# A change to a kernel

A Trainium2 kernel in Tile. Each change is traced through the code before it is run; then its result is given, and at the end why.

## The inputs

From the reference program:

~~~python
D_MODEL = 1024
BATCH = 1
SEQ = 2048
DEPTH = 1
DEC_BATCH = 8
DEC_SEQ = 4
PAST_LEN = 16384
PAGE_SIZE = 128
D_MIX = D_MODEL
GLA_HEADS = 4
GLA_DV = (D_MIX // 2) // GLA_HEADS
GLA_DK = GLA_DV // 2
GLA_KW = GLA_HEADS * GLA_DK
GLA_VW = GLA_HEADS * GLA_DV
GLA_GATE_RANK = 16
GLA_GATE_TAU = 16.0
SSD_INNER = D_MIX - GLA_VW
SSD_HEAD_DIM = 64
SSD_HEADS = SSD_INNER // SSD_HEAD_DIM
SSD_GROUPS = 2
SSD_STATE = 128
SSD_CONV = 4
SSD_CONV_CH = SSD_INNER + 2 * SSD_GROUPS * SSD_STATE
CHUNK = 64
MEM_LEN = 256
XA_HEADS = 4
XA_HEAD_DIM = D_MODEL // XA_HEADS
D_FF = -(-8 * D_MODEL // (3 * 256)) * 256
IN_SIZES = (GLA_KW, GLA_KW, GLA_VW, GLA_VW, GLA_GATE_RANK, SSD_INNER, SSD_CONV_CH, SSD_HEADS)
IN_COLS = sum(IN_SIZES)
EPS = 1e-6
kernel_name = 'hymba_gla_ssd_xmem_step'
~~~

The reference program's inputs, by name, type and shape:

~~~text
x_prompt: float32 [1, 2048, 1024]
x_sample: float32 [8, 4, 1024]
mem_prompt: float32 [1, 256, 1024]
state_gla: float32 [1, 8, 4, 64, 128]
state_ssm: float32 [1, 8, 8, 64, 128]
state_conv: float32 [1, 8, 3, 1024]
cache_mem_k: float32 [1, 8, 256, 4, 256]
cache_mem_v: float32 [1, 8, 256, 4, 256]
ln_mix_pre: float32 [1, 1024]
ln_mix_post: float32 [1, 1024]
w_in: float32 [1, 1024, 3096]
gla_gate_w2: float32 [1, 16, 256]
gla_gate_b: float32 [1, 256]
gla_norm_w: float32 [1, 128]
ssd_conv_w: float32 [1, 4, 1024]
ssd_conv_b: float32 [1, 1024]
ssd_dt_bias: float32 [1, 8]
ssd_A_log: float32 [1, 8]
ssd_D: float32 [1, 8]
ssd_norm_w: float32 [1, 512]
w_out: float32 [1, 1024, 1024]
ln_xa_pre: float32 [1, 1024]
ln_xa_post: float32 [1, 1024]
mem_norm_w: float32 [1, 1024]
w_xq: float32 [1, 1024, 1024]
w_xk: float32 [1, 1024, 1024]
w_xv: float32 [1, 1024, 1024]
w_xo: float32 [1, 1024, 1024]
ln_ffn_pre: float32 [1, 1024]
ln_ffn_post: float32 [1, 1024]
w_gate: float32 [1, 1024, 2816]
w_up: float32 [1, 1024, 2816]
w_down: float32 [1, 2816, 1024]
~~~

## The kernel

This version passes the check below. Parts that the changes do not touch are left out, as marked.

~~~python
from collections import deque
from contextlib import ExitStack
import numpy as np
import concourse.bass as bass
import concourse.tile as tile
from concourse import mybir
from concourse._compat import with_exitstack
from concourse.masks import make_identity
F32 = mybir.dt.float32
F32R = mybir.dt.float32r
I32 = mybir.dt.int32
AF = mybir.ActivationFunctionType
ALU = mybir.AluOpType
PSUM = bass.MemoryType.PSUM
P = 128
D = 1024
KT = D // P
BT = 512
CH = 128
NS = 32
NR = 8
FF = 2816
FT = FF // P
EPS = 1e-6
MEM = 256
AHEAD = 50
COLS = dict(gmix=KT, gxa=KT, gff=KT, gmem=KT, gate_b=2, glaw=1, convw=32, convb=8, dtb=8, alog=8, D=4, ssd_w=4)
def f(ap):
    return ap.bitcast(F32)
@with_exitstack
def hymba_kernel(ctx: ExitStack, tc: tile.TileContext, a: dict, o: dict, dbg: dict | None = None):
# ... lines 32 to 34 left out
    NB = seq // BT
    NCH = BT // CH
    const = ctx.enter_context(tc.tile_pool(name="const", bufs=1))
    sctx = ctx.enter_context(ExitStack())
    samp = sctx.enter_context(tc.tile_pool(name="samp", bufs=1, side="right"))
    wp = ctx.enter_context(tc.tile_pool(name="wp", bufs=2))
    small = ctx.enter_context(tc.tile_pool(name="small", bufs=4))
    acc = ctx.enter_context(tc.tile_pool(name="acc", bufs=4, space=PSUM))
    mx = ctx.enter_context(tc.tile_pool(name="mx", bufs=4, space=PSUM))
    def mxt():
        return mx.tile([P, 512], F32, name="mx")
    def acct():
        return acc.tile([P, 512], F32, name="acc")
    side, back = deque(), deque()
    def step(q):
        while q:
            try:
                next(q[0])
                return
            except StopIteration:
                q.popleft()
    def drain(q):
        while q:
            step(q)
    mixT = tc.dram_tile([P, 8, seq], F32, name="mixT")
    def cload(name, shape, src, eng=None):
        t = const.tile(shape, F32, name=name)
        (eng or nc.scalar).dma_start(out=t, in_=src)
        return t
    ident = const.tile([P, P], F32, name="ident")
    make_identity(nc, ident)
    ones = const.tile([P, P], F32, name="ones")
    nc.vector.memset(ones, 1.0)
    onesr = const.tile([P, P], F32R, name="onesr")
    nc.vector.memset(f(onesr), 1.0)
    epst = const.tile([P, 1], F32, name="epst")
    nc.vector.memset(epst, EPS)
    nhalf = const.tile([P, 8], F32, name="nhalf")
# ... lines 73 to 78 left out
    gmix, gxa, gff, gmem, gate_b, glaw, convb, dtb, alog, Dw, ssdw = (
        cv[n] for n in ("gmix", "gxa", "gff", "gmem", "gate_b", "glaw", "convb", "dtb", "alog", "D", "ssd_w"))
    convw = cv["convw"].rearrange("p (i j) -> p i j", j=4)
    last = [None]
    def wload(src, pieces=1, pool=None):
        raw = wp.tile([P, 1024], F32, name="wraw", bufs=3)
        nc.sync.dma_start(out=raw, in_=src)
        hi = (pool or wp).tile([P, 1024], F32R, name="whi")
        lo = (pool or wp).tile([P, 1024], F32R, name="wlo")
        w = 1024 // pieces
        with tc.high_priority(offset=AHEAD):
            for c in range(pieces):
                cs = slice(c * w, (c + 1) * w)
                last[0] = nc.scalar.activation(hi[:, cs], raw[:, cs], AF.Copy)
                nc.vector.tensor_tensor(lo[:, cs], raw[:, cs], f(hi)[:, cs], op=ALU.subtract)
        return raw, hi, lo
    def three(ps, wh, wl, ah, al, start, stop):
        nc.tensor.matmul(ps, lhsT=wh, rhs=ah, start=start, stop=False)
        nc.tensor.matmul(ps, lhsT=wh, rhs=al, start=False, stop=False)
        nc.tensor.matmul(ps, lhsT=wl, rhs=ah, start=False, stop=stop)
    def rstd_of(ss, n, width, rows=P, cols=1):
        ms = small.tile([P, 8], F32, name="ms")
        nc.vector.tensor_scalar(ms[:rows, :cols], ss, 1.0 / width, EPS, op0=ALU.mult, op1=ALU.add)
        rs = small.tile([P, 8], F32, name=n)
        nc.gpsimd.tensor_tensor(out=rs[:rows, :cols], in0=ms[:rows, :cols], in1=nhalf[:rows, :cols], op=ALU.pow)
        return rs
    def fold(dst, ps):
        nc.vector.tensor_copy(dst, ps[0:32])
        for g in range(1, 4):
            nc.vector.tensor_tensor(dst, ps[32 * g:32 * g + 32], dst, op=ALU.add)
    def softplus(out, ps, pl, rows, n):
        w = 8 * n
        x = pl.tile([P, 32], F32, name="spx")[:rows, :w]
        nc.vector.tensor_tensor(x.rearrange("p (c h) -> p c h", h=8), ps.rearrange("p (c h) -> p c h", h=8),
                                dtb[:rows].unsqueeze(1).broadcast_to([rows, n, 8]), op=ALU.add)
        e = pl.tile([P, 32], F32, name="spe")[:rows, :w]
        nc.scalar.activation(e, x, AF.Abs)
        nc.scalar.activation(e, e, AF.Exp, scale=-1.0)
        s = pl.tile([P, 32], F32, name="sps")[:rows, :w]
# ... lines 118 to 121 left out
        p = pl.tile([P, 32], F32, name="spp")[:rows, :w]
# ... lines 123 to 128 left out
    def logsig(out, pss, pl, w):
        t = pl.tile([P, 2, w], F32, name="lsg", bufs=1)
        for j, ps in enumerate(pss):
            nc.scalar.activation(t[:, j], ps[:, 0:w], AF.Abs, bias=gate_b[:, j:j + 1])
            nc.vector.tensor_scalar(out[:, j], ps[:, 0:w], gate_b[:, j:j + 1], 0.0, op0=ALU.add, op1=ALU.min)
        nc.scalar.activation(t, t, AF.Exp, scale=-1.0)
        nc.scalar.activation(t, t, AF.Ln, bias=1.0)
        nc.vector.tensor_tensor(out, out, t, op=ALU.subtract)
    s_xbc = samp.tile([P, 8, NR, 7], F32, name="s_xbc")
    s_z = samp.tile([P, 4, NS], F32, name="s_z")
    s_g = samp.tile([P, 4, NS], F32, name="s_g")
    s_q = samp.tile([P, 2, NS], F32, name="s_q")
    s_k = samp.tile([P, 2, NS], F32, name="s_k")
    s_sp = samp.tile([40, NS], F32, name="s_sp")
    s_v = samp.tile([NS, 512], F32, name="s_v")
    lctx = ExitStack()
    pa1 = lctx.enter_context(tc.tile_pool(name="pa1", bufs=1, reuse_waits="tile"))
    lpool = {}
    def left_pool(name):
        lpool[name] = lctx.enter_context(tc.tile_pool(name=name, bufs=1, reuse_waits="tile"))
    actx = ExitStack()
    def right_pool(name):
        return actx.enter_context(tc.tile_pool(name=name, bufs=1, side="right", reuse_waits="tile"))
# ... lines 152 to 154 left out
    def tables(name):
        tc.keep_in_program_order(nc.scalar.preload_act_table_set(name))
    xst, rbs = {}, {}
    def tokens(b):
        has_s = b == 0
        T = BT + (NS if has_s else 0)
        rb = pa1.tile([P, T], F32, name="rb")
        rcol = None
        if has_s:
            xt = pa1.tile([P, D], F32, name="xt")
            nc.scalar.dma_start(out=xt[:NS], in_=a["xs"])
            sss = small.tile([P, 8], F32, name="ss")
            nc.scalar.activation(xt[:NS], xt[:NS], AF.Square, accum_out=sss[:NS, 0:1])
            rss = rstd_of(sss[:NS, 0:1], "rs", D, rows=NS)
            dg = pa1.tile([P, P], F32, name="dg", bufs=2)
# ... lines 170 to 173 left out
            rcol = pa1.tile([P, 8], F32, name="rcol")
            nc.vector.tensor_copy(rcol[:NS, 4:5], rss[:NS, 0:1])
        ss = small.tile([P, 8], F32, name="ss")
        for i in range(4):
            if has_s:
                xt = pa.tile([P, D], F32, name=("E", "M", "lsg", "R")[i])
            else:
                xt = pa1.tile([P, D], F32, name="xt")
# ... lines 182 to 187 left out
        for i in range(4):
            dg = pa1.tile([P, P], F32, name="dg", bufs=2)
# ... lines 190 to 193 left out
    def activations(b):
        has_s = b == 0
        T = BT + (NS if has_s else 0)
        xh, xl = [], []
        sx = None
        if has_s:
            sx = pa1.tile([P, 8, NS], F32, name="sx")
# ... lines 201 to 203 left out
        if has_s:
            for c in range(4):
                t = pa.tile([P, 4, BT], F32, name=("z", "bd")[c // 2]) if c % 2 == 0 else t
# ... lines 207 to 209 left out
        for kt in range(KT):
            h = pa1.tile([P, T], F32R, name=f"xh{kt}")
            l = pa1.tile([P, T], F32R, name=f"xl{kt}")
# ... lines 213 to 218 left out
            else:
                xr = pa1.tile([P, T], F32, name="xr", bufs=2)
# ... lines 221 to 233 left out
    ahead = const.tile([P, 8], F32, name="ahead")
    nc.scalar.activation(ahead, alog, AF.Exp)
    nc.vector.tensor_scalar(ahead, ahead, -1.0, None, op0=ALU.mult)
    triu = const.tile([P, P], F32, name="triu")
    nc.gpsimd.affine_select(out=triu, in_=ones, pattern=[[1, P]], compare_op=ALU.is_ge, fill=0.0, base=0, channel_multiplier=-1)
    maski = const.tile([P, P], I32, name="maski")
    nc.vector.tensor_copy(maski, triu)
    carry = pstate.tile([P, 8, 3], F32, name="carry")
    nc.vector.memset(carry, 0.0)
    Sg = pstate.tile([P, 2, P], F32, name="Sg")
    nc.vector.memset(Sg, 0.0)
    Ss = pstate.tile([P, 512], F32, name="Ss")
    nc.vector.memset(Ss, 0.0)
    sel = pstate.tile([P, 4, 32], F32R, name="sel")
    nc.vector.memset(f(sel), 0.0)
    bsel = pstate.tile([64, 4, P], F32R, name="bsel")
# ... lines 250 to 253 left out
    bmask = pstate.tile([16, 8], F32, name="bmask")
    nc.vector.tensor_tensor(bmask, ident[:16, 0:8], ident[:16, 8:16], op=ALU.add)
    rmask = pstate.tile([P, BT], F32, name="rmask")
# ... lines 257 to 259 left out
    wqk = tc.dram_tile([2, 4, P, 2, 512], F32, name="wqk")
    wvo = tc.dram_tile([2, 4, P, 2, 512], F32, name="wvo")
    def memory():
      with ExitStack() as mctx:
        pm = mctx.enter_context(tc.tile_pool(name="pm", bufs=1, side="right"))
        def mt_(shape, name, dt=F32, bufs=1):
            return pm.tile(shape, dt, name=name, bufs=bufs)
# ... lines 267 to 269 left out
        def load(q):
            r = mt_([P, 2, MEM], "memr", bufs=2)
            nc.scalar.dma_start(out=r, in_=a["memT"][q * 2 * P:(q + 1) * 2 * P].rearrange("(k p) m -> p k m", p=P))
            raws.append(r)
        def parts(q):
            r = raws[q]
            for k in range(2):
                kt = 2 * q + k
                nc.scalar.activation(mh[:, kt], r[:, k], AF.Copy, scale=gmem[:, kt:kt + 1])
                nc.vector.scalar_tensor_tensor(ml[:, kt], r[:, k], gmem[:, kt:kt + 1], f(mh)[:, kt], op0=ALU.mult, op1=ALU.subtract)
# ... lines 280 to 305 left out
        def mload(src):
            count[0] += 1
            return wload(src, 2, None if count[0] % 2 else pm)
        def features(unit, out, u, hi, lo):
            _, wh, wl = mload(unit)
            ps = acct()
            for kt in range(KT):
                k0 = kt * P
                three(ps[:, 0:MEM], wh[:, k0:k0 + P], wl[:, k0:k0 + P], mh[:, kt], ml[:, kt], kt == 0, kt == KT - 1)
            raw = mt_([P, MEM], "kraw", bufs=2)
            nc.vector.tensor_tensor(raw, ps[:, 0:MEM], rbm, op=ALU.mult)
            nc.scalar.activation(hi[:, u % 2], raw, AF.Copy)
            nc.vector.tensor_tensor(lo[:, u % 2], raw, f(hi)[:, u % 2], op=ALU.subtract)
            nc.gpsimd.dma_start(out=out[u * P:(u + 1) * P], in_=raw)
# ... lines 320 to 332 left out
        def fold_vo(n, h, Vh, Vl):
            pss = [acct() for _ in range(2)]
            _, wh, wl = mload(a["w_xo"][n, h])
            for mt in range(2):
                for d in range(2):
                    ms = slice(mt * P, (mt + 1) * P)
                    three(pss[mt], Vh[:, d, ms], Vl[:, d, ms], wh[:, d * 512:(d + 1) * 512], wl[:, d * 512:(d + 1) * 512], d == 0, d == 1)
            for mt in range(2):
                t = mt_([P, 512], "fold", bufs=2)
                nc.scalar.copy(t, pss[mt])
                nc.gpsimd.dma_start(out=wvo[n, h][:, mt], in_=t)
# ... lines 344 to 358 left out
    def block(b):
        has_s = b == 0
        T = BT + (NS if has_s else 0)
        segs = [(0, 272), (272, 544)] if has_s else [(0, 512)]
        xh, xl, sx = xst.pop(b)
        rb, rcol = rbs.pop(b)
        def beside():
            step(side)
            for _ in range(3):
                step(back)
        def pieces(pss):
            if has_s:
                return [(pss[0][:, 0:272], 0, 272, False), (pss[1][:, 0:240], 272, 512, False), (pss[1][:, 240:272], 0, 32, True)]
            return [(pss[0], 0, 512, False)]
        def fm(u):
            _, wh, wl = w_first.pop() if w_first else wload(a["w_in_fm"][u])
            pss = [mxt() if has_s and u == 2 else acct() for _ in segs]
            for kt in range(KT):
                k0 = kt * P
                for si, (n0, n1) in enumerate(segs):
                    three(pss[si][:, :n1 - n0], wh[:, k0:k0 + P], wl[:, k0:k0 + P], xh[kt][:, n0:n1], xl[kt][:, n0:n1],
                          kt == 0, kt == KT - 1)
                if kt == 3 and u > 2:
                    step(back)
            return pieces(pss)
        def fm_narrow(u):
            raw = wp.tile([P, 1024], F32, name="wraw", bufs=3)
            nc.sync.dma_start(out=raw, in_=a["w_in_fm"][u])
            both = wp.tile([P, 1024], F32R, name="whi")
# ... lines 388 to 397 left out
        def keep(dst, pp, lo, hi, of_s):
            if has_s:
                r = rb[:, BT:T] if of_s else rb[:, lo:hi]
                if len(dst.shape) == 3:
                    pp, r = (t.rearrange("p (r t) -> p r t", t=4) for t in (pp, r))
                nc.vector.tensor_tensor(dst, pp, r, op=ALU.mult)
            else:
                nc.scalar.copy(dst, pp)
        xc_ = pa.tile([P, 8, BT], F32, name="xc")
        xc = [xc_[:, i] for i in range(8)]
        for i in range(8):
            pre = pa.tile([P, 3 + BT], F32, name="pre", bufs=2)
# ... lines 410 to 419 left out
        sp = pa.tile([40, BT], F32, name="sp")
# ... lines 421 to 431 left out
        dt = pa.tile([P, 32], F32, name="dt")
        lcl = pa.tile([P, 64], F32, name="lcl")
        lc, ll = lcl[:, 0:32], lcl[:, 32:64]
        wl_ = pa.tile([P, 64], F32, name="wl_")
        wdec, ell = wl_[:, 0:32], wl_[:, 32:64]
        lcT = pa.tile([16, BT], F32, name="lcT")
        def decays():
# ... lines 439 to 442 left out
            dA = pa.tile([P, 32], F32, name="dA")
# ... lines 444 to 453 left out
            hl = pa.tile([P, NCH, 16], F32R, name="hl")
# ... lines 455 to 463 left out
        em = pa.tile([P, 2, NCH], F32, name="em")
        el = pa.tile([P, 2, NCH], F32, name="el")
        ebl = pa.tile([P, 2, NCH], F32, name="ebl")
        bb = pa.tile([P, 4, BT], F32, name="bd")
# ... lines 468 to 490 left out
        z_ = pa.tile([P, 4, BT], F32, name="z")
# ... lines 492 to 497 left out
        if has_s:
            drain(back)
            late["pa2"] = right_pool("pa2")
            for i in range(2):
                am = late["pa2"].tile([P, 4, P], F32, name=f"attm{i}")
# ... lines 503 to 505 left out
        gt = pa2.tile([P, 4, BT], F32, name="gt")
# ... lines 507 to 514 left out
        def ssd_first(c):
            cs = slice(c * CH, (c + 1) * CH)
            R = pa.tile([16, 8, CH], F32R, name="R")
            nc.gpsimd.tensor_tensor(out=R, in0=lcT[:, cs].unsqueeze(1).broadcast_to([16, 8, CH]),
                                    in1=bmask.unsqueeze(2).broadcast_to([16, 8, CH]), op=ALU.mult)
            E = pa.tile([P, 8, CH], F32, name="E")
            M = pa.tile([P, 8, CH], F32, name="M")
# ... lines 522 to 524 left out
            xdt = pa.tile([P, 512], F32, name="xdt")
            nc.vector.tensor_tensor(v3(xdt), v3(px), dt[:, c * 8:(c + 1) * 8].unsqueeze(2).broadcast_to([P, 8, 64]), op=ALU.mult)
            xw = pa.tile([P, 512], F32, name="xw")
# ... lines 528 to 531 left out
            Bt = pa.tile([P, 256], F32, name="Bt")
# ... lines 533 to 536 left out
            cbm = pa.tile([P, 2, CH], F32, name="cbm")
# ... lines 538 to 553 left out
        def ssd_second(c, E, M, xdt, xw, Bt):
# ... lines 555 to 561 left out
            for j in range(4):
                yt = pa.tile([P, CH], F32, name="yt", bufs=2)
# ... lines 564 to 570 left out
        def chunks(first, second):
            t = first(0)
            yield
            for c in range(NCH):
                second(c, *t)
                if c + 1 < NCH:
                    t = first(c + 1)
                yield
# ... lines 579 to 581 left out
        q = pa2.tile([P, 2, BT], F32, name="q")
        k = pa2.tile([P, 2, BT], F32, name="k")
# ... lines 584 to 603 left out
        v = [pa2.tile([P, 512], F32, name=f"v{i}") for i in range(4)]
# ... lines 605 to 632 left out
        osq_ = pa.tile([P, 4, BT], F32, name="bd")
        osq = [osq_[:, i] for i in range(4)]
        def gla_first(c):
# ... lines 636 to 648 left out
            kt_ = pa2.tile([P, 256], F32, name="kt_")
            nc.scalar.copy(kt_, pk[:, 0:256])
            return am, kt_
        def gla_second(c, am, kt_):
            cs = slice(c * CH, (c + 1) * CH)
            Sp = pa2.tile([P, 2, P], F32, name="Sp")
# ... lines 655 to 681 left out
    def normed(tiles, sqs, groups, first, width, gains, b):
        pa2 = late["pa2"]
        def squares(i):
            if sqs is None:
                sq = pa2.tile([P, BT], F32, name="ysq", bufs=2)
                nc.gpsimd.tensor_tensor(out=sq, in0=tiles[i], in1=tiles[i], op=ALU.mult)
            else:
                sq = sqs[i]
            hi = pa2.tile([P, BT], F32R, name="sqh", bufs=2)
            nc.scalar.activation(hi, sq, AF.Copy)
            lo = pa2.tile([P, BT], F32R, name="sql", bufs=2)
            nc.gpsimd.tensor_tensor(out=lo, in0=sq, in1=f(hi), op=ALU.subtract)
            return hi, lo
# ... lines 695 to 705 left out
        r = pa2.tile([32, BT], F32, name="nr")
        nc.scalar.activation(r, ps[0:32], AF.Ln, scale=1.0 / width, bias=epst[0:32])
        nc.scalar.activation(r, r, AF.Exp, scale=-0.5)
        hl = pa2.tile([64, BT], F32R, name="nrhl")
# ... lines 710 to 713 left out
        for i in range(4):
# ... lines 715 to 718 left out
            mt = pa2.tile([P, BT], F32, name="mt", bufs=2)
# ... lines 720 to 728 left out
    def finish_a():
        drain(side)
        nc.scalar.dma_start(out=o["conv_p"], in_=carry)
        nc.scalar.dma_start(out=o["gla_p"], in_=Sg)
        nc.scalar.dma_start(out=o["ssm_p"], in_=Ss)
        actx.close()
# ... lines 735 to 737 left out
    def sample_mixer():
      samp2, mixS, rsel, rmk = (sm2[n] for n in ("pool", "mixS", "rsel", "rmk"))
      with ExitStack() as mctx:
        pm = mctx.enter_context(tc.tile_pool(name="sm", bufs=1, side="right", reuse_waits="tile"))
        def mt_(shape, name, dt=F32, bufs=1):
            return pm.tile(shape, dt, name=name, bufs=bufs)
# ... lines 744 to 762 left out
        def gla_state(r):
            t = mt_([P, 2, P], "Gs", bufs=2)
            nc.sync.dma_start(out=t, in_=a["state_gla"][r])
            return t
        def ssm_state(r):
            t = mt_([P, 512], "Ms", bufs=2)
            nc.sync.dma_start(out=t, in_=a["state_ssm"][r])
            return t
# ... lines 771 to 786 left out
        def sample_ssd():
# ... lines 788 to 820 left out
            R = mt_([8, 8, NS], "sR")
# ... lines 822 to 825 left out
            M = mt_([NS, 8, NS], "sM")
# ... lines 827 to 902 left out
        def sample_gla():
# ... lines 904 to 938 left out
            for h in range(4):
                nc.tensor.matmul(po[32 * h:32 * h + 32, 0:P], lhsT=am[:, h], rhs=s_v[:, h * P:(h + 1) * P], start=True, stop=False, tile_position=(0, 32 * h))
            for r in range(NR):
                qm = mt_([P, 4, NS], "gqm", bufs=2)
                nc.vector.tensor_tensor(qm, qz.rearrange("p j q t -> p (j q) t"), rmkt[:, r:r + 1].broadcast_to([P, 4, NS]), op=ALU.mult)
                Gr = gla_state(r)
                for h in range(4):
                    nc.tensor.matmul(po[32 * h:32 * h + 32, 0:P], lhsT=qm[:, h], rhs=Gr[:, h // 2], start=False, stop=r == NR - 1, tile_position=(0, 32 * h))
                yield
            ot = mt_([P, P], "got")
            ss = small.tile([P, 8], F32, name="ss")
# ... lines 950 to 974 left out
        yield
        yield from sample_ssd()
        yield from sample_gla()
    def both():
        step(side)
        step(back)
    def proj_tm(units, ah, al, s_act, done, s_done, beside=both, mid=None, last=False):
        nu = units.shape[1]
        for n in range(2):
            pss = [acct() for _ in range(4)]
            psv = mxt() if s_act else None
            def part(i, u, wh, wl):
                for kk in range(2):
                    kt = 2 * u + kk
                    three(pss[i], ah(kt, i), al(kt, i), wh[:, kk * 512:(kk + 1) * 512], wl[:, kk * 512:(kk + 1) * 512],
                          kt == 0, kt == 2 * nu - 1)
            tail = 2 if last and n == 1 else 0
            for u in range(nu - tail):
                wr, wh, wl = wload(units[n, u])
                for i in range(4):
                    part(i, u, wh, wl)
                    if i % 2 == 1:
                        beside()
                if s_act:
                    for kk in range(2):
                        kt = 2 * u + kk
                        g0 = (kt % 4) * 32
                        nc.tensor.matmul(psv[g0:g0 + 32], lhsT=s_act(kt), rhs=wr[:, kk * 512:(kk + 1) * 512], start=kt < 4,
                                         stop=kt >= 2 * nu - 4, tile_position=(0, g0))
            ends = [(u, *wload(units[n, u])[1:]) for u in range(nu - tail, nu)]
            for i in range(4):
                for u, wh, wl in ends:
                    part(i, u, wh, wl)
                done(n, i, pss[i])
            if s_act:
                s_done(n, psv)
            if n == 0 and mid:
                mid()
    def proj_fm(unit, ah, al, has_s):
        _, wh, wl = wload(unit)
        segs = [(0, 272), (272, 544)] if has_s else [(0, 512)]
        pss = [acct() for _ in segs]
        for kt in range(KT):
            k0 = kt * P
            for ps, (n0, n1) in zip(pss, segs):
                three(ps[:, :n1 - n0], wh[:, k0:k0 + P], wl[:, k0:k0 + P], ah[kt // 4][:, kt % 4, n0:n1], al[kt // 4][:, kt % 4, n0:n1],
                      kt == 0, kt == KT - 1)
        return [(ps[:, :n1 - n0], n0, n1) for ps, (n0, n1) in zip(pss, segs)]
    def norm_split(pool, parts, rows, gain, hi, lo, c0):
        hn = pool.tile([P, D], F32, name="hn")
        ss = small.tile([P, 8], F32, name="ss")
        w = D // len(parts)
        for n, p in enumerate(parts):
            nc.scalar.activation(hn[:rows, n * w:(n + 1) * w], p[:rows], AF.Square, accum_out=ss[:rows, n:n + 1])
        if len(parts) == 2:
            nc.vector.tensor_tensor(ss[:rows, 2:3], ss[:rows, 0:1], ss[:rows, 1:2], op=ALU.add)
        rs = rstd_of(ss[:rows, 2:3] if len(parts) == 2 else ss[:rows, 0:1], "rs", D, rows=rows)
        for n, p in enumerate(parts):
            nc.vector.tensor_scalar(hn[:rows, n * w:(n + 1) * w], p[:rows], rs[:rows, 0:1], None, op0=ALU.mult)
        yield
        for n in range(2):
            ps = mxt()
            for kk in range(4):
                kt = 4 * n + kk
                nc.tensor.transpose(ps[:, kk * rows:(kk + 1) * rows], hn[:rows, kt * P:(kt + 1) * P], ident[:rows, :rows])
            t = pool.tile([P, 512], F32, name="t512", bufs=2)
            tv = t[:, 0:4 * rows].rearrange("p (k t) -> p k t", t=rows)
            nc.vector.tensor_tensor(tv, ps[:, 0:4 * rows].rearrange("p (k t) -> p k t", t=rows),
                                    gain[:, 4 * n:4 * n + 4].unsqueeze(2).broadcast_to([P, 4, rows]), op=ALU.mult)
            nc.scalar.activation(hi[n][:, :, c0:c0 + rows], tv, AF.Copy)
            nc.gpsimd.tensor_tensor(out=lo[n][:, :, c0:c0 + rows], in0=tv, in1=f(hi[n])[:, :, c0:c0 + rows], op=ALU.subtract)
    def keep_half(t, ps, gain, ss):
        nc.vector.tensor_tensor(t, ps, gain, op=ALU.mult)
        nc.scalar.activation(ps, ps, AF.Square, accum_out=ss)
    def residual(parts, ss, rows, xs):
        st = small.tile([P, 8], F32, name="st", bufs=2)
        nc.vector.tensor_tensor(st[:rows, 0:1], ss[:rows, 0:1], ss[:rows, 1:2], op=ALU.add)
        rs = rstd_of(st[:rows, 0:1], "rs", D, rows=rows)
        for m, x in zip(parts, xs):
            nc.vector.scalar_tensor_tensor(m[:rows], m[:rows], rs[:rows, 0:1], x[:rows], op0=ALU.mult, op1=ALU.add)
    xctx = ExitStack()
    px = None
    def post_gain(pool, name, src, n, **kw):
        t = pool.tile([P, 512], F32, name=name, **kw)
        nc.scalar.dma_start(out=t, in_=a[src][:, n * 512:(n + 1) * 512].broadcast_to([P, 512]))
        return t
    def halves(pool):
        return [pool.tile([P, 4, BT], F32R, name="a", bufs=4) for _ in range(2)]
    def split(hi, lo, raw):
        nc.scalar.activation(hi, raw, AF.Copy)
        nc.vector.tensor_tensor(lo, raw, f(hi), op=ALU.subtract)
    tok = lambda t: (lambda kt, i: t[kt // 4][:, kt % 4, i * P:(i + 1) * P])
    half = lambda t: [t[:, 0:512], t[:, 512:1024]]
    hdst = lambda b, i, n: hX[b * BT + i * P:b * BT + (i + 1) * P, n * 512:(n + 1) * 512]
    hh, pp = {}, {}
    def end_x():
        while side:
            both()
    def x_mix(b, mid=None):
        xm = lpool["xm"]
        ah, al = halves(xm), halves(xm)
        for kt in range(KT):
            raw = xm.tile([P, BT], F32, name="raw", bufs=2)
            nc.scalar.dma_start(out=raw, in_=mixT[:, kt, b * BT:(b + 1) * BT])
            split(ah[kt // 4][:, kt % 4], al[kt // 4][:, kt % 4], raw)
        sss = [small.tile([P, 8], F32, name="sq2", bufs=8) for _ in range(4)]
        ht = [[None, None] for _ in range(4)]
        ga = {}
        ga[0] = post_gain(xm, "ga0", "ln_mix_post", 0)
        def done(n, i, ps):
            if n not in ga:
                ga[n] = post_gain(px, "ga", "ln_mix_post", n, bufs=2)
            ht[i][n] = xm.tile([P, 512], F32, name="h0", bufs=4) if n == 0 else px.tile([P, 512], F32, name="h1", bufs=4)
            keep_half(ht[i][n], ps, ga[n], sss[i][:, n:n + 1])
        proj_tm(a["w_out"], tok(ah), tok(al), None, done, None, mid=mid)
        end_x()
        if "xh" not in lpool:
            left_pool("xh")
        hh[b] = halves(lpool["xh"]), halves(lpool["xh"])
        def post():
            for i in range(4):
                x = px.tile([P, D], F32, name="x")
                nc.scalar.dma_start(out=x, in_=a["x"][b * BT + i * P:b * BT + (i + 1) * P])
                residual(ht[i], sss[i], P, half(x))
                for n in range(2):
                    nc.scalar.dma_start(out=hdst(b, i, n), in_=ht[i][n])
                yield from norm_split(px, ht[i], P, gxa, *hh[b], i * P)
                yield
        side.append(post())
    def x_scores(b):
        ph, pl = pp[b] = halves(px), halves(px)
        ah, al = hh.pop(b)
        def softmax(n, i, ps):
            sm = small.tile([P, 8], F32, name="sm")
            nm = small.tile([P, 8], F32, name="nm")
            p = px.tile([P, 2, MEM], F32, name="p", bufs=4)
            pv = ps.rearrange("p (h m) -> p h m", m=MEM)
            nc.vector.tensor_reduce(nm[:, 0:2], pv, axis=mybir.AxisListType.X, op=ALU.max, negate=True)
            for hd in range(2):
                nc.scalar.activation(p[:, hd], pv[:, hd], AF.Exp, bias=nm[:, hd:hd + 1], accum_out=sm[:, hd:hd + 1])
            nc.vector.reciprocal(sm[:, 0:2], sm[:, 0:2])
            for hd in range(2):
                nc.vector.tensor_scalar(p[:, hd], p[:, hd], sm[:, hd:hd + 1], None, op0=ALU.mult)
            def turn():
                pt = mxt()
                for j in range(4):
                    nc.tensor.transpose(pt[:, j * P:(j + 1) * P], p[:, j // 2, (j % 2) * P:(j % 2 + 1) * P], ident)
                pv = pt.rearrange("p (k t) -> p k t", t=P)
                cs = slice(i * P, (i + 1) * P)
                nc.scalar.activation(ph[n][:, :, cs], pv, AF.Copy)
                nc.vector.tensor_tensor(pl[n][:, :, cs], pv, f(ph[n])[:, :, cs], op=ALU.subtract)
                yield
            side.append(turn())
        proj_tm(wqk.rearrange("n u p k c -> n u p (k c)"), tok(ah), tok(al), None, softmax, None)
    def x_values(b):
        ph, pl = pp.pop(b)
        sss = [small.tile([P, 8], F32, name="sq2", bufs=8) for _ in range(4)]
        at = [[None, None] for _ in range(4)]
        ga = {}
        def done(n, i, ps):
            if n not in ga:
                ga[n] = post_gain(px, "ga", "ln_xa_post", n, bufs=2)
            at[i][n] = px.tile([P, 512], F32, name=("p", "h1")[n], bufs=4)
            keep_half(at[i][n], ps, ga[n], sss[i][:, n:n + 1])
        proj_tm(wvo.rearrange("n u p k c -> n u p (k c)"), tok(ph), tok(pl), None, done, None)
        end_x()
        def post():
            for i in range(4):
                x = px.tile([P, D], F32, name="x")
                for n in range(2):
                    nc.scalar.dma_start(out=half(x)[n], in_=hdst(b, i, n))
                residual(at[i], sss[i], P, half(x))
                for n in range(2):
                    nc.scalar.dma_start(out=hdst(b, i, n), in_=at[i][n])
                yield
        side.append(post())
    def s_proj(units, act, out, ss, gain):
        for n in range(2):
            ps = mxt()
            for u in range(4):
                w = ps_.tile([P, 1024], F32, name="sraw", bufs=2)
                nc.sync.dma_start(out=w, in_=units[n, u])
                for kk in range(2):
                    kt = 2 * u + kk
                    g0 = (kt % 4) * 32
                    nc.tensor.matmul(ps[g0:g0 + 32], lhsT=act[:, kt], rhs=w[:, kk * 512:(kk + 1) * 512], start=kt < 4, stop=kt >= 4,
                                     tile_position=(0, g0))
                yield
            sl = slice(n * 512, (n + 1) * 512)
            fold(out[:, sl], ps)
            if ss is not None:
                j = px.tile([P, 512], F32, name="t512", bufs=2)
                nc.scalar.activation(j[:NS], out[:, sl], AF.Square, accum_out=ss[:NS, n:n + 1])
                ga = post_gain(px, "ga", gain, n, bufs=2)
                nc.vector.tensor_tensor(out[:, sl], out[:, sl], ga[:NS], op=ALU.mult)
    def s_T(src, gain, scale):
        t = ps_.tile([P, KT, NS], F32, name="sT", bufs=2)
        ps = mxt()
        for kt in range(KT):
            nc.tensor.transpose(ps[:, kt * NS:(kt + 1) * NS], src[:, kt * P:(kt + 1) * P], ident[:NS, :NS])
        pv = ps[:, 0:KT * NS].rearrange("p (k t) -> p k t", t=NS)
        if gain is not None:
            nc.vector.tensor_tensor(t, pv, gain.unsqueeze(2).broadcast_to([P, KT, NS]), op=ALU.mult)
        else:
            nc.vector.tensor_scalar(t, pv, scale, None, op0=ALU.mult)
        return t
    sv = {}
    ps_ = None
    def samples():
        nonlocal ps_
        yield from sample_mixer()
        if "mixS" in dbg:
            nc.sync.dma_start(out=dbg["mixS"], in_=sm2["mixS"])
        ps_ = xctx.enter_context(tc.tile_pool(name="ps", bufs=1, side="right", reuse_waits="tile"))
        for st in (s_mix, s_query, s_attend, s_out):
            yield from st()
    def s_mix():
        m = ps_.tile([NS, D], F32, name="s_h")
        ss = small.tile([P, 8], F32, name="s_sq", bufs=1)
        yield from s_proj(a["w_out"], sm2["mixS"], m, ss, "ln_mix_post")
        x = ps_.tile([NS, D], F32, name="s_x")
        nc.scalar.dma_start(out=x, in_=a["xs"])
        residual([m], ss, NS, [x])
        hn = ps_.tile([NS, D], F32, name="s_x")
        ss = small.tile([P, 8], F32, name="ss")
# ... lines 1200 to 1206 left out
    def s_query():
        q = ps_.tile([NS, D], F32, name="s_x")
        yield from s_proj(a["w_xq"], sv["hT"], q, None, None)
        yield
        sv["qT"] = s_T(q, None, 1.0 / 16)
        yield
    def s_attend():
        q = sv["qT"]
        psc = mxt()
        for r in range(NR):
            qm = ps_.tile([P, KT, NS], F32, name="sqm", bufs=1)
            nc.vector.tensor_tensor(qm, q, sm2["rmk"][:, r].rearrange("p s t -> p (s t)").unsqueeze(1).broadcast_to([P, KT, NS]), op=ALU.mult)
            for kt in range(KT):
                hd = kt // 2
                if kt % 4 == 0:
                    kr = ps_.tile([P, 4, MEM], F32, name="sraw", bufs=2)
# ... lines 1223 to 1227 left out
        nm = small.tile([P, 8], F32, name="nm")
        sm = small.tile([P, 8], F32, name="sm")
        nc.vector.tensor_reduce(nm[:, 0:1], psc[:, 0:MEM], axis=mybir.AxisListType.X, op=ALU.max, negate=True)
        p = ps_.tile([P, MEM], F32, name="sp_", bufs=1)
# ... lines 1232 to 1238 left out
        pT = ps_.tile([P, 8, NS], F32, name="spT", bufs=1)
# ... lines 1240 to 1242 left out
        for r in range(NR):
            pm_ = ps_.tile([P, 8, NS], F32, name="sqm", bufs=1)
            nc.vector.tensor_tensor(pm_, pT, sm2["rmk"][:, r].rearrange("p s t -> p (s t)").unsqueeze(1).broadcast_to([P, 8, NS]), op=ALU.mult)
            for mt in range(2):
                vr = ps_.tile([P, D], F32, name="sraw", bufs=2)
                nc.sync.dma_start(out=vr, in_=a["cache_v"][r][:, mt])
                for hd in range(4):
                    nc.tensor.matmul(po[32 * hd:32 * hd + 32, 0:256], lhsT=pm_[:, 4 * mt + hd], rhs=vr[:, hd * 256:(hd + 1) * 256],
                                     start=r == 0 and mt == 0, stop=r == NR - 1 and mt == 1, tile_position=(0, 32 * hd))
                yield
        ot = ps_.tile([P, MEM], F32, name="sp_", bufs=1)
# ... lines 1254 to 1258 left out
        so = ps_.tile([P, KT, NS], F32, name="sT", bufs=2)
# ... lines 1260 to 1262 left out
    def s_out():
        m = ps_.tile([NS, D], F32, name="s_x")
        ss = small.tile([P, 8], F32, name="s_sq", bufs=1)
        yield from s_proj(a["w_xo"], sv["oT"], m, ss, "ln_xa_post")
        residual([m], ss, NS, [sv["h"]])
        nc.scalar.dma_start(out=hXs, in_=m)
        yield
    fh = {}
    pf1 = None
    def hload(pool, b, i):
        rows = P if i < 4 else NS
        h = pool.tile([P, D], F32, name="h")
        nc.scalar.dma_start(out=h[:rows], in_=hX[b * BT + i * P:b * BT + (i + 1) * P] if i < 4 else hXs)
        return h, rows
    def f_norm(b):
        fh[b] = [[pf1.tile([P, 4, BT + NS], F32R, name="hf", bufs=4) for _ in range(2)] for _ in range(2)]
        for i in range(5 if b == 0 else 4):
            h, rows = hload(pf1, b, i)
            yield from norm_split(pf1, [h], rows, gff, *fh[b], i * P)
            yield
    def open_x():
        nonlocal px
        finish_a()
        samp2 = sctx.enter_context(tc.tile_pool(name="samp2", bufs=1, side="right"))
        sm2["pool"] = samp2
        sm2["mixS"] = samp2.tile([P, 8, NS], F32, name="mixS")
        sm2["rsel"] = samp2.tile([NS, NR], F32, name="rsel")
        sm2["rmk"] = samp2.tile([P, NR, NR, 4], F32, name="rmk")
        px = xctx.enter_context(tc.tile_pool(name="px", bufs=1, side="right", reuse_waits="tile"))
        back.append(samples())
    x_mix(0, open_x)
    for b in range(NB):
        end_x()
        x_scores(b)
        if b < NB - 1:
            x_mix(b + 1)
        else:
            end_x()
            drain(back)
            lctx.close()
            pf1 = ctx.enter_context(tc.tile_pool(name="pf1", bufs=1, reuse_waits="tile"))
            back.append(f_norm(0))
            step(back)
        x_values(b)
    drain(side)
    drain(back)
    xctx.close()
    sctx.close()
    pf = ctx.enter_context(tc.tile_pool(name="pf", bufs=1, side="right", reuse_waits="tile"))
    ga_ff = pf.tile([P, D], F32, name="ga_ff")
    nc.scalar.dma_start(out=ga_ff, in_=a["ln_ffn_post"].broadcast_to([P, D]))
    def fblock(b):
        has_s = b == 0
        n_t = 5 if has_s else 4
        hh, hl = fh.pop(b)
        gh, gl = [], []
        s_f = pf.tile([P, FT, NS], F32, name="s_f") if has_s else None
        for t in range(FT):
            if t % 4 == 0:
                n = min(4, FT - t)
                both = pf.tile([P, 4, BT + NS], F32R, name="a", bufs=11)
                gh.append(both)
                gl.append(pf.tile([P, 4, BT + NS], F32R, name="a", bufs=11) if n == 4 else None)
            pg = proj_fm(a["w_gate"][t], hh, hl, has_s)
            pu = proj_fm(a["w_up"][t], hh, hl, has_s)
            q = t // 4
            hi, lo = (gh[q][:, t % 4], gl[q][:, t % 4]) if gl[q] is not None else (gh[q][:, t % 4], gh[q][:, 2 + t % 4])
            for (g_, n0, n1), (u_, _, _) in zip(pg, pu):
                s = pf1.tile([P, 512], F32, name="t512", bufs=2)[:, :n1 - n0]
# ... lines 1332 to 1335 left out
                if n1 == BT + NS:
                    nc.gpsimd.tensor_copy(s_f[:, t], s[:, BT - n0:])
        def hip(kt, i):
            return gh[kt // 4][:, kt % 4, i * P:(i + 1) * P]
        def lop(kt, i):
            if gl[kt // 4] is None:
                return gh[kt // 4][:, 2 + kt % 4, i * P:(i + 1) * P]
            return gl[kt // 4][:, kt % 4, i * P:(i + 1) * P]
        final = b == NB - 1
        if not final:
            side.append(f_norm(b + 1))
            step(side)
        m = [pf.tile([P, D], F32, name="m", bufs=5) for _ in range(n_t)]
        sss = [small.tile([P, 8], F32, name="sq2", bufs=8) for _ in range(n_t)]
        hs = {}
        if final:
            for i in range(4):
                t = f(pf1.tile([P, 4, BT + NS], F32R, name="hf", bufs=4)).rearrange("p k t -> p (k t)")[:, 0:D]
                nc.scalar.dma_start(out=t, in_=hX[b * BT + i * P:b * BT + (i + 1) * P])
                hs[i] = t
        def finish(i):
            h, rows = (hs[i], P) if final else hload(pf, b, i)
            residual([m[i]], sss[i], rows, [h])
            nc.scalar.dma_start(out=o["y"][b * BT + i * P:b * BT + (i + 1) * P] if i < 4 else o["ys"], in_=m[i][:rows])
        def done(n, i, ps):
            keep_half(half(m[i])[n], ps, half(ga_ff)[n], sss[i][:, n:n + 1])
            if final and n == 1:
                finish(i)
        def s_done(n, ps):
            t = half(m[4])[n][:NS]
            fold(t, ps)
            j = pf1.tile([P, 512], F32, name="t512", bufs=2)
            nc.scalar.activation(j[:NS], t, AF.Square, accum_out=sss[4][:NS, n:n + 1])
            nc.vector.tensor_tensor(t, t, half(ga_ff)[n][:NS], op=ALU.mult)
        proj_tm(a["w_down"], hip, lop, (lambda kt: s_f[:, kt]) if has_s else None, done, s_done, last=final)
        drain(side)
        if not final:
            for i in range(n_t):
                finish(i)
    for b in range(NB):
        fblock(b)
def _fm(w):
    k, n = w.shape
    return np.ascontiguousarray(w.reshape(k // P, P, n // P, P).transpose(2, 1, 0, 3)).reshape(n // P, P, k)
def _tm(w):
    k, n = w.shape
    return np.ascontiguousarray(w.reshape(k // 256, 2, P, n // 512, 512).transpose(3, 0, 2, 1, 4)).reshape(n // 512, k // 256, P, 1024)
def _cols(g):
    return np.ascontiguousarray(g.reshape(-1, P).T)
def layout(i):
# ... lines 1386 to 1393 left out
    cols = {
        "gmix": _cols(i["ln_mix_pre"][0]), "gxa": _cols(i["ln_xa_pre"][0]), "gff": _cols(i["ln_ffn_pre"][0]), "gmem": _cols(i["mem_norm_w"][0]),
        "gate_b": _cols(i["gla_gate_b"][0]), "glaw": i["gla_norm_w"][0].reshape(P, 1),
        "convw": i["ssd_conv_w"][0].reshape(4, 8, P).transpose(2, 1, 0).reshape(P, 32), "convb": _cols(i["ssd_conv_b"][0]),
# ... lines 1398 to 1400 left out
    return {
# ... lines 1402 to 1411 left out
        "gla_gate_w2": i["gla_gate_w2"][0],
        "w_out": _tm(i["w_out"][0]), "w_xq": _tm(i["w_xq"][0]), "w_xqT": _tm(np.ascontiguousarray(i["w_xq"][0].T)), "w_xk": _fm(i["w_xk"][0]), "w_xv": _fm(i["w_xv"][0]),
        "w_xo": _tm(i["w_xo"][0]), "w_gate": _fm(i["w_gate"][0]), "w_up": _fm(i["w_up"][0]), "w_down": _tm(i["w_down"][0]),
    }
def out_shapes(seq):
    return {
        "y": (seq, D), "ys": (NS, D), "gla_p": (P, 2, P), "ssm_p": (P, 512), "conv_p": (P, 8, 3), "mk": (D, MEM), "mv": (D, MEM),
        "gla_s": (NR, P, 2, P), "ssm_s": (NR, P, 512), "conv_s": (P, 8, NR, 3),
    }
def unlay(r, seq):
    return (
        r["y"].reshape(1, seq, D), r["ys"].reshape(NR, 4, D),
        r["gla_p"].transpose(1, 0, 2).reshape(1, 1, 4, 64, P), r["ssm_p"].T.reshape(1, 1, 8, 64, P),
        r["conv_p"].transpose(2, 1, 0).reshape(1, 1, 3, D), r["mk"].T.reshape(1, 1, MEM, 4, 256), r["mv"].T.reshape(1, 1, MEM, 4, 256),
        r["gla_s"].transpose(0, 2, 1, 3).reshape(1, NR, 4, 64, P), r["ssm_s"].transpose(0, 2, 1).reshape(1, NR, 8, 64, P),
        r["conv_s"].transpose(2, 3, 1, 0).reshape(1, NR, 3, D),
    )
def kernel(**inputs):
# ... lines 1430 to 1435 left out
    for name, v in layout(inputs).items():
        arr = np.ascontiguousarray(v)
        arrays[f"in_{name}_dram"] = arr
        ins[name] = nc.dram_tensor(f"in_{name}_dram", arr.shape, mybir.dt.from_np(arr.dtype), kind="ExternalInput").ap()
    for name, shape in out_shapes(seq).items():
        outs[name] = nc.dram_tensor(f"out_{name}_dram", shape, F32, kind="ExternalOutput").ap()
# ... lines 1442 to 1447 left out
~~~

## The check

Each version is built for the chip and then run in the instruction-level simulator with its race detector on. The run must end, and the outputs must be finite and agree with the reference within bounds. A version can fail by a data race, a semaphore race, a deadlock, NaN or inf, wrong values, a read of memory that it has not written, or a refusal by the build. The simulator fills memory that was never written with NaN and refuses most reads of bytes that still belong to an earlier tile. Tile gives a tile its slot at its first write; tiles of one tag take their slots in the order in which the code first writes them, while other ready work may be reordered; a deadlock over slots is found when the kernel is built.

## Change 1, to the kernel above

~~~diff
--- before.py
+++ after.py
@@ -975,26 +975,25 @@
         yield
         yield from sample_ssd()
         yield from sample_gla()
-    def both():
-        step(side)
-        step(back)
-    def proj_tm(units, ah, al, s_act, done, s_done, beside=both, mid=None, last=False):
+    WHOLE = ((0, (0, 1, 2, 3)), (1, (0, 1, 2, 3)))
+    def proj_tm(units, ah, al, done, s_act=None, s_done=None, plan=WHOLE, mid=None, last=False):
         nu = units.shape[1]
-        for n in range(2):
-            pss = [acct() for _ in range(4)]
+        for k, (n, tiles) in enumerate(plan):
+            pss = {i: acct() for i in tiles}
             psv = mxt() if s_act else None
             def part(i, u, wh, wl):
                 for kk in range(2):
                     kt = 2 * u + kk
                     three(pss[i], ah(kt, i), al(kt, i), wh[:, kk * 512:(kk + 1) * 512], wl[:, kk * 512:(kk + 1) * 512],
                           kt == 0, kt == 2 * nu - 1)
-            tail = 2 if last and n == 1 else 0
+            tail = 2 if last and k == len(plan) - 1 else 0
             for u in range(nu - tail):
                 wr, wh, wl = wload(units[n, u])
-                for i in range(4):
+                for i in tiles:
                     part(i, u, wh, wl)
                     if i % 2 == 1:
-                        beside()
+                        step(side)
+                        step(back)
                 if s_act:
                     for kk in range(2):
                         kt = 2 * u + kk
@@ -1002,13 +1001,13 @@
                         nc.tensor.matmul(psv[g0:g0 + 32], lhsT=s_act(kt), rhs=wr[:, kk * 512:(kk + 1) * 512], start=kt < 4,
                                          stop=kt >= 2 * nu - 4, tile_position=(0, g0))
             ends = [(u, *wload(units[n, u])[1:]) for u in range(nu - tail, nu)]
-            for i in range(4):
+            for i in tiles:
                 for u, wh, wl in ends:
                     part(i, u, wh, wl)
                 done(n, i, pss[i])
             if s_act:
                 s_done(n, psv)
-            if n == 0 and mid:
+            if k == 0 and mid:
                 mid()
     def proj_fm(unit, ah, al, has_s):
         _, wh, wl = wload(unit)
@@ -1069,7 +1068,8 @@
     hh, pp = {}, {}
     def end_x():
         while side:
-            both()
+            step(side)
+            step(back)
     def x_mix(b, mid=None):
         xm = lpool["xm"]
         ah, al = halves(xm), halves(xm)
@@ -1086,24 +1086,25 @@
                 ga[n] = post_gain(px, "ga", "ln_mix_post", n, bufs=2)
             ht[i][n] = xm.tile([P, 512], F32, name="h0", bufs=4) if n == 0 else px.tile([P, 512], F32, name="h1", bufs=4)
             keep_half(ht[i][n], ps, ga[n], sss[i][:, n:n + 1])
-        proj_tm(a["w_out"], tok(ah), tok(al), None, done, None, mid=mid)
-        end_x()
-        if "xh" not in lpool:
-            left_pool("xh")
-        hh[b] = halves(lpool["xh"]), halves(lpool["xh"])
-        def post():
-            for i in range(4):
-                x = px.tile([P, D], F32, name="x")
-                nc.scalar.dma_start(out=x, in_=a["x"][b * BT + i * P:b * BT + (i + 1) * P])
-                residual(ht[i], sss[i], P, half(x))
-                for n in range(2):
-                    nc.scalar.dma_start(out=hdst(b, i, n), in_=ht[i][n])
-                yield from norm_split(px, ht[i], P, gxa, *hh[b], i * P)
-                yield
-        side.append(post())
+            if n == 1:
+                side.append(post(i))
+        def post(i):
+            if b not in hh:
+                if "xh" not in lpool:
+                    left_pool("xh")
+                hh[b] = halves(lpool["xh"]), halves(lpool["xh"])
+            x = px.tile([P, D], F32, name="x")
+            nc.scalar.dma_start(out=x, in_=a["x"][b * BT + i * P:b * BT + (i + 1) * P])
+            residual(ht[i], sss[i], P, half(x))
+            for n in range(2):
+                nc.scalar.dma_start(out=hdst(b, i, n), in_=ht[i][n])
+            yield from norm_split(px, ht[i], P, gxa, *hh[b], i * P)
+            yield
+        plan = ((0, (0, 1, 2, 3)), (1, (0, 1)), (1, (2, 3))) if b == 0 else WHOLE
+        proj_tm(a["w_out"], tok(ah), tok(al), done, plan=plan, mid=mid)
     def x_scores(b):
         ph, pl = pp[b] = halves(px), halves(px)
-        ah, al = hh.pop(b)
+        ah, al = hh[b]
         def softmax(n, i, ps):
             sm = small.tile([P, 8], F32, name="sm")
             nm = small.tile([P, 8], F32, name="nm")
@@ -1125,7 +1126,8 @@
                 nc.vector.tensor_tensor(pl[n][:, :, cs], pv, f(ph[n])[:, :, cs], op=ALU.subtract)
                 yield
             side.append(turn())
-        proj_tm(wqk.rearrange("n u p k c -> n u p (k c)"), tok(ah), tok(al), None, softmax, None)
+        plan = ((0, (0, 1)), (0, (2, 3)), (1, (0, 1, 2, 3))) if b == 0 else WHOLE
+        proj_tm(wqk.rearrange("n u p k c -> n u p (k c)"), tok(ah), tok(al), softmax, plan=plan)
     def x_values(b):
         ph, pl = pp.pop(b)
         sss = [small.tile([P, 8], F32, name="sq2", bufs=8) for _ in range(4)]
@@ -1136,18 +1138,17 @@
                 ga[n] = post_gain(px, "ga", "ln_xa_post", n, bufs=2)
             at[i][n] = px.tile([P, 512], F32, name=("p", "h1")[n], bufs=4)
             keep_half(at[i][n], ps, ga[n], sss[i][:, n:n + 1])
-        proj_tm(wvo.rearrange("n u p k c -> n u p (k c)"), tok(ph), tok(pl), None, done, None)
-        end_x()
-        def post():
-            for i in range(4):
-                x = px.tile([P, D], F32, name="x")
-                for n in range(2):
-                    nc.scalar.dma_start(out=half(x)[n], in_=hdst(b, i, n))
-                residual(at[i], sss[i], P, half(x))
-                for n in range(2):
-                    nc.scalar.dma_start(out=hdst(b, i, n), in_=at[i][n])
-                yield
-        side.append(post())
+            if n == 1:
+                side.append(post(i))
+        def post(i):
+            x = px.tile([P, D], F32, name="x")
+            for m in range(2):
+                nc.scalar.dma_start(out=half(x)[m], in_=hdst(b, i, m))
+            residual(at[i], sss[i], P, half(x))
+            for m in range(2):
+                nc.scalar.dma_start(out=hdst(b, i, m), in_=at[i][m])
+            yield
+        proj_tm(wvo.rearrange("n u p k c -> n u p (k c)"), tok(ph), tok(pl), done)
     def s_proj(units, act, out, ss, gain):
         for n in range(2):
             ps = mxt()
@@ -1289,11 +1290,13 @@
         sm2["rsel"] = samp2.tile([NS, NR], F32, name="rsel")
         sm2["rmk"] = samp2.tile([P, NR, NR, 4], F32, name="rmk")
         px = xctx.enter_context(tc.tile_pool(name="px", bufs=1, side="right", reuse_waits="tile"))
-        back.append(samples())
     x_mix(0, open_x)
     for b in range(NB):
-        end_x()
+        while len(side) > (2 if b == 0 else 0):
+            step(side)
         x_scores(b)
+        if b == 0:
+            back.append(samples())
         if b < NB - 1:
             x_mix(b + 1)
         else:
@@ -1367,7 +1370,7 @@
             j = pf1.tile([P, 512], F32, name="t512", bufs=2)
             nc.scalar.activation(j[:NS], t, AF.Square, accum_out=sss[4][:NS, n:n + 1])
             nc.vector.tensor_tensor(t, t, half(ga_ff)[n][:NS], op=ALU.mult)
-        proj_tm(a["w_down"], hip, lop, (lambda kt: s_f[:, kt]) if has_s else None, done, s_done, last=final)
+        proj_tm(a["w_down"], hip, lop, done, (lambda kt: s_f[:, kt]) if has_s else None, s_done, last=final)
         drain(side)
         if not final:
             for i in range(n_t):
~~~

### Trace

1. The hunks in order.
 - `proj_tm`: `both` and `beside` go; a `plan` of (column half, token tiles) replaces the fixed `range(2)` by `range(4)`; `pss` becomes a dict of `acc` PSUM tiles; `tail` and `mid` key on the phase index `k`; `done` moves ahead of `s_act`, `s_done`.
 - `end_x`: the two steps are written inline.
 - `x_mix`: `post` becomes one generator per token tile, appended in `done` when `n == 1`; `hh[b]` and pool `xh` are created inside it; block 0 uses a three-phase plan; the closing `end_x()` goes. Tags `x`, `hn`, `t512`, `h0`, `h1`, `ga`, `a`.
 - `x_scores`: `hh[b]` instead of `hh.pop(b)`; a three-phase plan for block 0. Tags `p`, `a`.
 - `x_values`: `post(i)` per tile, `end_x()` gone. Tags `p`, `h1`, `x`.
 - `open_x` and the main loop: `samples()` is appended after `x_scores(0)`; the pre-loop drain leaves up to two generators for block 0.
 - `fblock`: the call is reordered.

2. Names and arguments. All printed calls of `proj_tm` match the new signature: `w_down` passes `done`, then the `s_act` lambda or None, then `s_done`, `last=final`. `both` in `fblock` and `fm_narrow` is a local tile, and `beside` in `block` is its own function, so the deleted `both` has no printed user left. `pss[i]` with dict keys 0..3 serves `part` and `done`. `post` is defined before `proj_tm` runs, hence before `done` first calls it.

3. Phases of `x_mix(0)`. `nu` is 4 for `w_out` (1024 / 256). Phase k=0: n=0, four tiles, then `mid` runs `open_x`, which drains `side` and opens `px`. Phase k=1: tiles 0, 1, n=1; the side steps find nothing; `done(1,0)` makes `ga[1]` in `px` and appends post(0), `done(1,1)` appends post(1). `px` exists by then. Phase k=2: tiles 2, 3; `i % 2 == 1` holds only for i=3, so one side step per unit, four in all.

4. What is a step worth? `step` does `next(q[0])` and returns on a yield; a StopIteration pops and goes on to the next generator in the same call. A `post` yields inside `norm_split` and again at its end, so two steps emit it entirely. The four steps of phase k=2 emit post(0) and post(1) whole. `done(1,2)` and `done(1,3)` append the rest: `side` is [post1 spent, post2, post3], length 3.

5. Are all four token tiles of `hh[0]` written, in emission order, before `x_scores(0)` reads them? The loop `while len(side) > (2 if b == 0 else 0)` takes one step: post1 pops, post2 gives its first half. Length 2. `ah, al = hh[b]` finds the entry that post(0) made. Phase (0, (0, 1)) reads columns 0..255, written by posts 0 and 1. Its four steps: u=0 post2 second half; u=1 post3 first half; u=2 post3 second half; u=3 pops post3. Phase (0, (2, 3)) then reads columns 256..511, all written. The count has one step to spare, and Tile sees write before read.

6. Does post2's late write clash with reads of the same tile? Tile tracks these tensors and the column ranges differ; should it still order the write after the earlier reads, that order points backward in the program and makes no cycle. The matmuls of phase 0 need only posts 0 and 1.

7. Why keep the entry? With `pop`, post3, started in `x_scores(0)`, would meet `b not in hh` and allocate again. `hh[b]` stays, and each b is a new key. For b=1 `xh` tag `a` (bufs=4) recycles hh[0], whose last reads are in `x_scores(0)`; posts of `x_mix(1)` are emitted in `x_values(0)`, later. No slot cycle arises.

8. Pool stack. `left_pool("xh")` is now entered inside post(0), still after `px` and with no left pool opened in between; previously it came after the same `open_x`. `sm` and then `ps` go on the right side above `px` in the same order, only later. Sizes and nesting are unchanged; `lctx.close()` follows `end_x()` and `drain(back)`.

9. `ga`, tag in `px`, bufs=2. In block 0 `ga[1]` now lives across phase k=2, and `s_proj` allocates `ga` from the same tag. Could samples take two more `ga` tiles in between and starve it? `back.append(samples())` now comes after `x_scores(0)`, so no sample code runs there. In WHOLE plans every `done` of one n runs in a contiguous loop without a step, so `ga` is used up before another is created. This closes on the moved append.

10. `p`, bufs=4. Block 0: p0, p1 after phase 0; four steps of phase 1 emit both turns; p2, p3 follow; eight steps of phase 2 finish their turns before four new `p` tiles. The last four turns go into `x_mix(1)`, with 8 steps in its n=0 phase alone. So `pp[0]` is fully written before `x_values(0)`, although the closing `end_x()` is gone. For the last b, the `end_x()` in the else branch does it.

11. `h0`, `h1`, `x`, `hn`. Posts of `x_mix(1)` (eight steps) run in `x_values(0)`, which offers 16; all are emitted before `at[i][1]` takes tag `h1` at n=1. `at[i][0]` takes `p` after all turns. `hn` and `x` have one slot, and `step` finishes one post before the next, so each tile's reads precede the next write. `x_values` posts are drained by the loop head (`> 0` for b ≥ 1) before `x_scores(1)` reuses `p`. After the last block `drain(side)` does the same.

12. `small`: `sq2` has 8 slots; `x_mix(0)`, `x_mix(1)` take four each, and `x_values(0)` reuses the first four, whose readers (posts of block 0) were emitted in `x_scores(0)`. `ss`, `ms`, `rs`, `st` are consumed before a yield.

13. PSUM. is settled: phases with two tiles use two `acc` slots of four, each its own bank, with `start` at kt 0, so no two of these accumulation groups share a bank; the PSUM page of the Trainium skill says that two groups open at once in the same bank and quadrant cannot both be opened with the first-matmul flag. `mx` tiles of posts and turns do not survive a yield, so samples holding banks across yields meet no new holder. The sample bodies are partly left out and stay unjudged.

14. DRAM order. `x_values` post reads `hdst(b, i, m)` after `x_mix` posts of that b wrote it: block 0's in `x_scores(0)`, block b+1's during `x_values(b)`. The Trainium skill's DMA page says DMAs need a completion wait; `hX` accesses are ordered by Tile if it is a tracked DRAM tile, and its definition lies in an unprinted part. The relation of emission order is unaltered. `f_norm(0)` reads `hXs` after `drain(back)` completed `s_out`.

15. Weighing. The riskiest new access is the read of columns 256..511 of `hh[0]` in phase (0, (2, 3)) while posts 2 and 3 were left pending; the four `step(side)` calls of phase (0, (0, 1)) close it with one to spare. The second risk, `ga` across the split phase, closes on the moved `samples()`. No certain fault stands; the forecast is a pass, with residual doubt on slots in unprinted sample code.

Verdict before the run: it passes the check (chance of passing: 86 in 100).

### Result

The version passed the check.

## Why change 1 passed

A near version read memory that it had not written, or went out of bounds:

~~~text
RuntimeError: Attempt to read data for sbuf tensor a_8712 (id: 1173) accessed memory that's potentially conflicting with
  - attm0_2380 (line 502, id: 305)
~~~

From that version to this one:

~~~diff
--- before.py
+++ after.py
@@ -1105,5 +1105,5 @@
     def x_scores(b):
         ph, pl = pp[b] = halves(px), halves(px)
-        ah, al = hh.pop(b)
+        ah, al = hh[b]
         def softmax(n, i, ps):
             sm = small.tile([P, 8], F32, name="sm")
~~~

The riskiest point is the life of `hh[0]`. The loop `while len(side) > (2 if b == 0 else 0)` enters `x_scores(0)` with two generators left: tile 2's post is half done, having already evaluated `*hh[b]`, and tile 3's has not started. Tile 3's post starts there and tests `if b not in hh`. `ah, al = hh[b]` leaves the entry, so it writes columns 384 to 511 of the tiles that `ah` and `al` name, before phase `(0, (2, 3))` reads them.

The near version differs only in `hh.pop(b)`. There tile 3's post finds no entry and takes four fresh `a` tiles from `xh`, while the matmuls of tile 3 read the old ones, whose columns 384 to 511 nobody wrote. The message reports a read of an `a` tile whose memory still conflicts with `attm0`, an earlier tile of `pa2`. It does not name the pool or the columns; the pair is likely this one. The rule comes from the code (membership in `hh` decides allocation) and from the check (most reads of bytes that still belong to an earlier tile are refused, here the matmul's). The passing kernel popped safely because `end_x()` had drained every post first.

On a chip. No chip run of this version is shown, and a pass in the simulator leaves that open.

The trace in hindsight. Step 5 with step 7 decided it: the side-step count (three steps finish posts 2 and 3, one to spare) and the kept entry. Step 7 foretold the near version's second allocation, without following it to the unwritten read.

Step 12 is false at "whose readers (posts of block 0) were emitted in `x_scores(0)`": posts 0 and 1 read theirs in `x_mix(0)`, post 2 in the drain loop, only post 3 in `x_scores(0)`. Step 14 repeats this: "block 0's in `x_scores(0)`" holds only for post 3's `hX` writes. Neither conclusion changes, since all precede `x_values(0)`.

Steps 13 and 14 left the sample bodies and the `hX` definition unjudged; the pass settles both for the simulator only.

To carry over. When a drain is loosened so that generators outlive the point where a shared dictionary entry was popped, check whether a generator that has not started still looks the entry up and allocates if it is missing.
